# A change to a kernel

A Trainium2 kernel in raw Bass. Each change is traced through the code before it is run; then its result is given, and at the end why.

## The inputs

From the reference program:

~~~python
D_MODEL = 1024
BATCH = 1
SEQ = 256
DEPTH = 2
N_A_LAYERS = DEPTH // 2
N_B_LAYERS = DEPTH - N_A_LAYERS
PLE_DIM = 256
SSM_DIM = D_MODEL
SSM_GROUP_DIM = 16
SSM_GROUPS = SSM_DIM // SSM_GROUP_DIM
SSM_STATE = 64
SSM_CHUNK = 128
N_HEADS = 8
HEAD_DIM = 64
Q_BLOCK = 128
REL_BUCKETS = 32
REL_MAX_EXACT = REL_BUCKETS // 2
REL_MAX_DIST = 128
D_FF = 2816
CONV_WIDTH = 3
NEG_INF = -1e30
EPS = 1e-6
A_HEADS = 8
A_KV_HEADS = 2
A_WIDTH = A_HEADS * HEAD_DIM
A_KV_WIDTH = A_KV_HEADS * HEAD_DIM
IDX_HEADS = 4
IDX_DIM = 64
IDX_SCALE = (IDX_HEADS * IDX_DIM) ** -0.5
TOPK_MAX = 256
POOL_WINDOWS = (2, 4, 8, 16)
POOL_GROUP = 128
POOL_WIDTH = POOL_GROUP * len(POOL_WINDOWS)
EVEN_MIX_WIDTH = A_WIDTH + POOL_WIDTH
EVEN_IN_COLS = A_WIDTH + 2 * A_KV_WIDTH + IDX_HEADS * IDX_DIM + IDX_DIM + IDX_HEADS + POOL_WIDTH
C_HEADS = 16
C_WIDTH = C_HEADS * HEAD_DIM
D_FF_2 = -(-8 * D_MODEL // (3 * 256)) * 256
N_EVEN = (DEPTH + 1) // 2
N_ODD = DEPTH // 2
def setup_inputs(seed=0):
    out = dict(first_inputs(seed))
    for name, value in second_inputs(seed + 1).items():
        if name != "x":
            out[name + "_2"] = value
    return out
def setup_inputs(seed=0):
    import zlib
    import numpy as np
    out = dict(_drawn_inputs(seed))
    spreads = {}
    factors = {'ssm_norm': 3.835,
     'ssm_lambda_re': 8.0,
     'lambda_q1': 3.418,
     'lambda_k1': 4.62,
     'lambda_q2': 2.94,
     'lambda_k2': 4.326,
     'ple_norm': 3.691,
     'ev_q_norm_g_2': 8.0,
     'ev_k_norm_g_2': 8.0}
    for name, (base, spread) in spreads.items():
        noise = np.random.default_rng([zlib.crc32(name.encode()), seed]).standard_normal(out[name].shape)
        drawn = base * np.exp(spread * noise) if base else spread * noise
        out[name] = __import__('jax').numpy.asarray(drawn.astype(out[name].dtype))
    for name, factor in factors.items():
        out[name] = (out[name] * factor).astype(out[name].dtype)
    return out
~~~

## The kernel

This version passes the check below. Parts that the changes do not touch are left out, as marked.

~~~python
import math
from contextlib import ExitStack
import numpy as np
import concourse.bass as bass
from concourse import mybir
P = 128
D = 1024
T = 256
KT = D // P
TT = T // P
FF = 2816
STEPS = FF // (2 * P)
GROUPS, GDIM, STATE = 64, 16, 64
# ... lines 14 to 23 left out
RING = 6
SPLIT = 3
QUARTERS = 4
STAGES = [("w_in", 4), ("glu", 8), ("ffn0", 3 * STEPS), ("ple0", 5), ("kvq", 12), ("wo", 4),
          ("ffn1", 3 * STEPS), ("ple1", 5), ("evin", 7), ("evout", 4), ("ffn2", 3 * STEPS),
          ("qkv", 12), ("out", 4), ("ffn3", 3 * STEPS)]
START, BANK, N_SLOTS, _u = {}, {}, 0, 0
for _name, _n in STAGES:
# ... lines 32 to 41 stand in the diff
COLS, _c = {}, 0
for _name, _n in [("gain", len(GAINS) * KT), ("conv", 2 * 22 * 8), ("dskip", KT), ("qk", 2),
                  ("subln", 1), ("evqk", 2), ("lam", 4), ("pscale", 4), ("ones", P),
                  ("ident", P)]:
    COLS[_name] = (_c, _c + _n)
    _c += _n
N_COLS = _c
MIX = 15264
# ... lines 50 to 60 left out
class Count:
    def __init__(self, sem):
        self.sem, self.n, self.i, self.per = sem, 0, None, 0
# ... lines 64 to 67 left out
    def leave(self, turns):
        assert self.n - self.base == self.per, (self.n - self.base, self.per)
        self.n, self.i = self.base + self.per * turns, None
class Counts:
# ... lines 72 to 77 left out
    def up(self, ins, name):
        c = self.of(name)
        c.n += 1
        ins.then_inc(c.sem, 1)
# ... lines 82 to 84 left out
    def tell(self, name):
        c = self.of(name)
        c.n += 1
        self.eng.sem_inc(c.sem, 1)
    def wait(self, name, k=1):
        c = self.of(name)
        c.n += k
        self.eng.wait_ge(c.sem, c.value())
# ... lines 93 to 96 left out
    def leave(self, turns):
        for name in self.looped:
            self.of(name).leave(turns)
def program(nc, a, out):
# ... lines 101 to 103 left out
    with ctx:
        def sb(name, shape, dt=f32):
            return ctx.enter_context(nc.sbuf_tensor(name, shape, dt))
        ring = sb("ring", [P, RING, 2048])
        with nc.sbuf_tensor("s5_work", [P, 2, SPLIT, 2048], f32) as s5_work:
            pass
        w_hi = sb("w_hi", [P, SPLIT, 2048], f32r)
        w_lo = sb("w_lo", [P, SPLIT, 2048], f32r)
        x = sb("x", [P, KT, T])
        sq = sb("sq", [P, KT, T])
        par = sb("par", [P, N_COLS])
        rstd = sb("rstd", [P, T])
        tok = sb("tok", [P, 4])
        little = sb("little", [P, 8])
        with nc.sbuf_tensor("mix_r", [P, MIX], f32r) as mix_r:
            pass
# ... lines 120 to 126 stand in the diff
        aux = [side[:, i] for i in range(2)]
        eps, neg_lam, sub_g, lam_e = little[:, 0:1], little[:, 1:2], little[:, 2:3], little[:, 3:5]
        def pcol(name, lo=0, n=None):
            s, e = COLS[name]
            return par[:, s + lo:(s + lo + n) if n else e]
        ident, ones = pcol("ident"), pcol("ones")
        def gain(name, m):
            return pcol("gain", GAIN[name] * KT + m, 1)
        sems = {}
        def sem(name):
            if name not in sems:
                sems[name] = ctx.enter_context(nc.semaphore(name))
            return sems[name]
        ring_full = [sem(f"ring_full{i}") for i in range(RING)]
        DMAS = ["par", "x", "s5_par", "s5_mat", "s5_c", "s5_t", "pe0", "pe1", "bias_oh", "bias_w",
                "bias_r", "halves", "causal", "stickmask", "outd"]
        dma = {n: sem(f"dma_{n}") for n in DMAS}
        def carve(*sizes):
            at, views = 0, []
            for shape in sizes:
# ... lines 147 to 152 left out
                views.append(v)
# ... lines 154 to 166 left out
        s_craw, s_cn = halves(flat(s_cs)[:, 2048:4096]), halves(flat(s_sn)[:, 2048:3072], GDIM)
        s_t0, s_t1 = halves(flat(s_sn)[:, 3072:4096], GDIM), halves(ring[:, 0, 0:1024], GDIM)
        s_bt, s_bn = halves(ring[:, 5]), halves(ring[:, 0, 1024:2048], GDIM)
        s_ab = s_in[:, 0].rearrange("p k (a b) -> p k a b", b=32)
        def own(v, h):
            return v[STATE * h:STATE * h + STATE], slice(GDIM * h, GDIM * h + GDIM)
# ... lines 173 to 203 left out
        def hi(name):
            return opnd[SET[name]][:, 0]
        def lo(name):
            return opnd[SET[name]][:, 1]
        block = ctx.enter_context(nc.Block())
        @block.sync
        def _(sp):
            def load(r, slot):
                sp.dma_start(ring[:, r], a["stream"][slot].rearrange("a p n -> (a p) n")).then_inc(ring_full[r], 16)
# ... lines 213 to 219 left out
            def steady(first, turns):
                with sp.Fori(0, turns) as i:
                    for r in range(RING):
                        sp.wait_ge(sem("w_ready"), i * RING + (first - RING + r + 1))
                        load(r, bass.ds(i * RING + (first + r), 1))
            def listed(first, end):
                for s in range(first, end):
                    sp.wait_ge(sem("w_ready"), s - RING + 1)
                    load(s % RING, slice(streamed(s), streamed(s) + 1))
            first = START["qkv"] // RING * RING
            after = first + 3 * RING
            steady(RING, first // RING - 1)
            listed(first, after)
# ... lines 233 to 240 left out
        def _(pool):
            c = Counts(pool, sem)
            def low_part(s, k=0):
                c.wait("w_hi_ready")
                r, b = (s + k) % RING, (s + k) % SPLIT
                for q in range(QUARTERS):
                    cols = slice(q * 2048 // QUARTERS, (q + 1) * 2048 // QUARTERS)
                    ins = nc.gpsimd.tensor_tensor(w_lo[:, b, cols], ring[:, r, cols], w_hi[:, b, cols].bitcast(f32),
                                                  ALU.subtract)
                c.up(ins, "w_ready")
# ... lines 251 to 253 left out
            c.up(nc.gpsimd.memset(s_r[:, :, 0:1], 0.0), "s5_zero")
            for n in range(KT):
                z, m = s_z[:, n % 2], s_m[:, n % 2]
                c.wait("s5_prod", 2)
                if n:
                    c.wait("s5_p", 3)
# ... lines 260 to 266 stand in the diff
                turns = (end - first) // RING
                with pool.Fori(0, turns) as i:
                    c.enter(i, w_hi_ready=RING, w_ready=RING)
                    for k in range(RING):
                        low_part(first, k)
                    c.leave(turns)
                for s in range(first + turns * RING, end):
                    low_part(s)
            low_parts(START["glu"] + SPLIT, START["evout"] + SPLIT)
            c.wait("pool_in", 2)
            src, dst = e_u, e_pb
            for g in range(4):
                wdt = 2 ** g
                c.up_and_wait(nc.gpsimd.tensor_tensor(dst[:, g:, 16:], src[:, g:, 16:], src[:, g:, 16 - wdt:16 + T - wdt],
                                                      ALU.add), "pool_step")
                src, dst = dst, e_pa if g % 2 == 0 else e_pb
# ... lines 283 to 285 left out
                     "pool_step")
            pool.wait_ge(sem("pool_step"), c.of("pool_step").value())
            c.up(nc.gpsimd.tensor_tensor(e_cnt, e_cnt, e_u[:, :, 16:], ALU.subtract), "pooled")
            low_parts(START["evout"] + SPLIT, N_SLOTS)
        @block.scalar
# ... lines 291 to 301 stand in the diff
                while ahead[0] <= min(s, N_SLOTS - 1):
                    high_part(ahead[0])
                    ahead[0] += 1
            def new_operand(name, squares=True):
                for m in range(KT):
                    if squares:
                        c.up(A(sq[:, m], x[:, m], ACT.Square), "sq_ready")
                    c.up(A(hi(name)[:, m], x[:, m], ACT.Copy, scale=gain(name, m)), "hi_ready")
            def from_psum(name, m, src, buf, scale=1.0):
                b = buf[:, m % 2]
                if m >= 2:
                    act.wait_ge(sem("lo_ready"), KT * UNIT[name] + m - 1)
                c.up_and_wait(A(b, src, ACT.Copy, scale=scale), "act_step")
                c.up(A(hi(name)[:, m], b, ACT.Copy), "hi_ready")
            def rms(tokens=False):
                nc.scalar.preload_act_table_set("natural_log_exp_and_others")
                c.wait("ssq")
                c.up_and_wait(A(rstd[:], aux[1][:, 0:T], ACT.Ln, scale=1.0 / D, bias=eps), "act_step")
                c.up(A(rstd[:], rstd[:], ACT.Exp, scale=-0.5), "rstd")
                if tokens:
                    c.up_and_wait(A(tok[:, 2:4], aux[0][:, 0:2], ACT.Ln, scale=1.0 / D, bias=eps), "act_step")
                    c.up(A(tok[:, 2:4], tok[:, 2:4], ACT.Exp, scale=-0.5), "rstd_tok")
            act.dma_start(s_prep, a["s5_par"]).then_inc(dma["s5_par"], 16)
            act.dma_start(s_tmat, a["tmat"]).then_inc(dma["s5_t"], 16)
            act.wait_ge(dma["s5_par"], 16)
            w = s_small
            c.up(A(w[:, 0], s_prep[:, 2], ACT.Exp), "dt")
            c.wait("s5_mu")
            c.up(A(w[:, 8], w[:, 1], ACT.Exp), "mag")
            c.up(A(batch_order(w[:, 9]), pair_order(w[:, 1]), ACT.Exp, scale=2.0), "mag")
            c.wait("s5_turn")
            c.up(A(w[:, 6], w[:, 4], ACT.Sin, scale=TWO_PI), "s5_sc")
            c.up(A(w[:, 7], w[:, 4], ACT.Sin, scale=TWO_PI / 2), "s5_sc")
            act.wait_ge(dma["par"], 16)
            act.wait_ge(dma["x"], 16)
# ... lines 337 to 365 stand in the diff
                c.up_and_wait(A(s_cs[:, q], s_sn[:, q], ACT.Sin, scale=TWO_PI / 2), "s5_sin")
                c.up(A(s_sn[:, q], s_sn[:, q], ACT.Sin, scale=TWO_PI), "s5_sin")
                c.up_and_wait(A(s_cs[:, q], s_cs[:, q], ACT.Square), "s5_sin")
                c.up(A(s_cs[:, q], s_cs[:, q], ACT.Copy, scale=-2.0, bias=1.0), "s5_tables")
            def decay(n):
                if n:
                    c.wait("s5_scan", 2)
# ... lines 373 to 378 stand in the diff
                c.wait("s5_ab_ps")
                c.up(A(s_in[:, 0, r], acc[:, 2 * r:2 * r + 2].rearrange("p a b -> p (a b)"), ACT.Copy), "s5_ab_sb")
            c.wait("k0_ps")
            act.wait_ge(sem("s5_zero"), 2)
            for q in range(4):
                r = slice(32 * q, 32 * q + 32)
                c.up(A(s_k0[r, :, r], side[r, 0, 0:T].rearrange("p (m c) -> p m c", c=32), ACT.Copy), "k0_sb")
            s5_tables(2)
            s5_tables(3)
            def s5_act(m):
# ... lines 389 to 391 left out
                c.up(A(hi("s5")[:, m], b, ACT.Copy), "hi_ready")
# ... lines 393 to 398 left out
            high_parts_to(START["glu"] + 1)
            s5_act(KT - 2)
            s5_act(KT - 1)
            high_parts_to(START["glu"] + 2)
            def operand_tile(name, m):
                c.wait("x_ready")
                c.up(A(sq[:, m], x[:, m], ACT.Square), "sq_ready")
                c.up(A(hi(name)[:, m], x[:, m], ACT.Copy, scale=gain(name, m)), "hi_ready")
            for m in range(KT):
                s = START["glu"] + m
                high_parts_to(s + 2)
                act.wait_ge(sem("mm_done"), s + 1)
                c.up(A(f_gg[:, 0], up[m % 2][:, 1], ACT.Sigmoid), "gated")
                if m == KT - 1:
                    high_parts_to(s + 3)
                operand_tile("ffn0", m)
            def ffn(l, end):
                S = START[f"ffn{l}"]
                def tile(parity, part):
# ... lines 418 to 420 left out
                    c.up(A(opnd[1][:, 0, 2 * parity + part], h_ps, ACT.Copy), "h_hi")
                def slot(k, i=None):
                    if i is None:
                        high_parts_to(S + k + 3)
                    else:
                        high_part(S + k + 3, i)
                    j, part = (0, k) if k < 2 else ((k + 1) // 3, (k - 2) % 3)
                    if part != 2:
                        tile(j % 2, part)
                high_parts_to(S + 2)
                rms()
                for k in range(8):
                    slot(k)
                turns = 4 if end else 3
                with act.Fori(0, turns) as i:
                    c.enter(i, g_ready=4, gated=4, h_raw=4, h_hi=4, w_hi_ready=6)
                    for k in range(8, 14):
                        slot(k, i)
                    c.leave(turns)
                ahead[0] = S + 11 + 6 * turns
                for k in range(8 + 6 * turns, 32):
                    slot(k)
                if end:
                    high_parts_to(S + 34)
                    for m in range(KT):
                        operand_tile(end, m)
            def pe_operand(l):
                act.wait_ge(dma[f"pe{l}"], 16)
                for k in range(2):
                    c.up(A(opnd[1][:, 0, 6 + k], f_pe[:, k], ACT.Copy), "pe_hi")
            def ple(l, ends):
                S = START[f"ple{l}"]
                high_parts_to(S + 3)
                rms()
                for g in range(4):
# ... lines 456 to 458 left out
                    high_parts_to(S + g + 4)
                    for m in (2 * g, 2 * g + 1):
                        operand_tile(ends[0], m)
                for name in ends[1:]:
                    new_operand(name, squares=False)
            def residual(name, S):
                for m in range(KT):
                    high_parts_to(S + m // 2 + (3 if m >= 6 else 2))
                    operand_tile(name, m)
            def head_norms(n, count, raw, sqb, sq_r, first, banks):
                if n < count:
                    if n >= 2:
                        act.wait_ge(sem("qk_ready"), first + n - 1)
                    c.wait("hn_raw")
                    c.up_and_wait(A(sqb[:, n % 2], raw[:, n % 3], ACT.Square), "act_step")
                    if n:
                        act.wait_ge(sem("hn_ssq"), first + n)
                    c.up(A(sq_r[:, 0], sqb[:, n % 2], ACT.Copy), "hn_sq")
                if 1 <= n <= count:
# ... lines 478 to 480 left out
                    act.wait_ge(dve_read, first + n)
                    c.up_and_wait(A(b, banks[(n - 1) % 2], ACT.Ln, scale=1.0 / HD, bias=eps), "hn_ln")
                    c.up(A(b, b, ACT.Exp, scale=-0.5), "hn_rstd")
            def softmax_exp(n, lbuf, st):
# ... lines 485 to 487 left out
                for e in range(2):
                    L = lbuf[:, b].rearrange("p (c k) -> p c k", c=2)[:, e, 0:nk]
                    c.up(A(L, L, ACT.Exp, bias=st[:, 40 + 2 * b + e:41 + 2 * b + e],
                           accum_out=st[:, 44 + 2 * b + e:45 + 2 * b + e]), "exps")
            def attn_copy(n, at, per):
                nk = n % 2 + 1
                c.wait("at_ps")
                src = up[n % 2][:].rearrange("p a t -> p (a t)").rearrange("p (j k q) -> p j k q", j=per, k=4 // per)
                for j in range(per):
                    t = (n // 2) % 2
                    dst = at[:, per * t + j].rearrange("p (k q) -> p k q", k=2)[:, 0:nk, (n % 2) * P:(n % 2) * P + P]
                    c.up(A(dst, src[:, j, 0:nk], ACT.Copy), "at_sb")
            act.dma_start(f_pe[:, 0:2], a["p0"]).then_inc(dma["pe0"], 16)
            pe_operand(0)
            ffn(0, "ple0")
# ... lines 503 to 521 left out
            for n in range(2 * HEADS + 10):
# ... lines 523 to 527 left out
                if n % 2 and 9 <= n < 2 * HEADS + 9:
                    h = (n - 9) // 2
                    c.wait("o_ssq")
                    c.up_and_wait(A(d_q[:, h], aux[h % 2][:, T:2 * T], ACT.Ln, scale=1.0 / P, bias=eps), "o_ln")
# ... lines 532 to 539 left out
                if n == 0:
                    head_norms(8, 8, d_tmp, d_sq, d_sq_r, 0, [aux[0], aux[1]])
            residual("ffn1", START["wo"])
            act.dma_start(f_pe[:, 0:2], a["p1"]).then_inc(dma["pe1"], 16)
            pe_operand(1)
            ffn(1, "ple1")
            ple(1, ["even"])
            S = START["evin"]
            high_parts_to(S + 2)
# ... lines 549 to 553 left out
            rms(True)
            e_relu = e_at.rearrange("p a b -> p (a b)").rearrange("p (q h k) -> p q h k", q=2, h=4)
            for n in range(3 + 1):
                high_parts_to(S + (3, 5, 6, 8)[n])
                if n in (1, 2):
                    nk = P * n
                    c.wait("idx_ps")
                    c.up(A(e_relu[:, n - 1, :, 0:nk], acc[:, 0:4, 0:nk], ACT.Relu), "idx_relu")
                if n == 0:
                    act.wait_ge(dma["halves"], 32)
                    c.up(A(e_half_r, e_half, ACT.Copy), "half_r")
                head_norms(n, 3, e_tmp, e_sq, e_sq_r, 8, [aux[0], aux[1]])
            high_parts_to(S + 9)
            for n in range(8 + 5):
# ... lines 568 to 571 left out
                if n >= 6 and n % 2 == 0:
                    c.wait("pv")
                    h = n // 2 - 3
                    from_psum("mixed", h, aux[h % 2][:, 0:T], e_out)
            for m in range(4):
                c.wait("pool_ps")
                from_psum("mixed", 4 + m, acc[:, m, 0:T], e_out, pcol("pscale", m, 1))
            residual("ffn2", START["evout"])
            ffn(2, "odd")
            S = START["qkv"]
            high_parts_to(S + 2)
# ... lines 583 to 585 left out
            rms(True)
            for t in range(STICK_HALVES):
                if t % 2 == 0:
                    high_parts_to(S + min(t // 2, 12) + 2)
                p = stick_pair(t - 3)
                if p is not None:
# ... lines 592 to 594 left out
                    c.up(A(k_a[:, p % 2], k_z[:, p % 3], ACT.Exp), "a_sb")
                p = stick_pair(t - 1)
                if p is not None:
                    c.wait("z_abs")
                    b = k_t[:, p % 2]
                    c.up_and_wait(A(b, b, ACT.Exp, scale=-1.0), "act_step")
                    c.up(A(b, b, ACT.Ln, bias=1.0), "log1p")
                p = stick_pair(t - 4)
                if p is not None:
                    act.wait_ge(sem("stick_pv"), p + 1)
                    from_psum("stick", p, aux[p % 2][:, 0:T], k_out)
# ... lines 606 to 608 left out
        def _(dve):
# ... lines 610 to 613 left out
            def low_tile(name, m, squares=True):
                c.wait("hi_ready")
                c.up(V.scalar_tensor_tensor(lo(name)[:, m], x[:, m], gain(name, m), hi(name)[:, m].bitcast(f32),
                                            ALU.mult, ALU.subtract), "lo_ready")
                if squares:
                    add_square(m)
            def low_of(name, m, buf):
                c.wait("hi_ready")
                c.up(V.tensor_tensor(lo(name)[:, m], buf[:, m % 2], hi(name)[:, m].bitcast(f32), ALU.subtract),
                     "lo_ready")
# ... lines 624 to 632 left out
            c.up(V.memset(eps, EPS), "eps")
# ... lines 634 to 648 left out
            c.tell("s5_turn")
# ... lines 650 to 656 left out
            def w_low(s):
                c.wait("w_hi_ready")
                c.up(TTo(w_lo[:, s % SPLIT], ring[:, s % RING], w_hi[:, s % SPLIT].bitcast(f32), ALU.subtract), "w_ready")
            def evacuate(s):
                dve.wait_ge(sem("mm_done"), START["w_in"] + s + 1)
                dst = sq[:, 2 * s:2 * s + 2].rearrange("p a (s j) -> p a s j", s=2)
# ... lines 663 to 668 stand in the diff
                step(TTo(s_t1, src, g1, ALU.mult))
                for h in range(2):
                    t0, t1 = own(s_t0, h)[0], own(s_t1, h)[0]
                    (d0, cols), (d1, _) = own(dst0, h), own(dst1, h)
                    c.up(TTo(d0[:, :, cols], t0[:, 0], t1[:, 1], op0), name)
                    c.up(TTo(d1[:, :, cols], t1[:, 0], t0[:, 1], op1), name)
                dve.wait_ge(sem(name), c.of(name).value())
            def turns(g):
                q = slice(8 * g, 8 * g + 8)
                step(TTo(s_cs[:, q], s_tmat.unsqueeze(1).broadcast_to([P, 8, P]),
                         w[:, 5, q].unsqueeze(2).broadcast_to([P, 8, P]), ALU.mult))
# ... lines 680 to 689 stand in the diff
            also(V.tensor_scalar(w[:, 16], w[:, 16], -2.0, 1.0, ALU.mult, ALU.add))
            step(TTo(w[:, 11], w[:, 6], w[:, 8], ALU.mult))
            also(TTo(w[:, 10], w[:, 16], w[:, 8], ALU.mult))
            step(TTo(w[:, 19], w[:, 11], li, ALU.mult))
            also(STT(w[:, 18], w[:, 10], -1.0, lr, ALU.add, ALU.mult))
            step(TTo(w[:, 2], w[:, 11], lr, ALU.mult))
# ... lines 696 to 700 left out
            step(TTo(w[:, 13], w[:, 2], w[:, 17], ALU.mult))
            also(TTo(w[:, 2], w[:, 12], w[:, 11], ALU.mult))
            also(TTo(w[:, 19], w[:, 13], w[:, 11], ALU.mult))
            step(TTo(w[:, 3], w[:, 13], w[:, 10], ALU.mult))
            also(TTo(w[:, 14], w[:, 18], w[:, 19], ALU.subtract))
            step(TTo(w[:, 15], w[:, 2], w[:, 3], ALU.add))
# ... lines 707 to 717 stand in the diff
            c.wait("lam_exp")
            step(TTo(neg_lam, little[:, 4:5], little[:, 3:4], ALU.subtract))
# ... lines 720 to 726 stand in the diff
            complex_product(s5_cm[:, 0, 1], s5_cm[:, 1, 1], s_cn, 14, 15, ALU.subtract, ALU.add, "s5_cm")
            evacuate(2)
            turns(2)
            turns(3)
            w_low(START["glu"])
            evacuate(3)
            def both(table, n):
                return table[:, 4 * n:4 * n + 4].unsqueeze(1).broadcast_to([P, 2, 4, P])
            def s5_products(n):
# ... lines 736 to 741 left out
                bu = acc[:, 2 * b:2 * b + 2].rearrange("p e (i k t) -> p k (e i) t", i=2, k=2)
# ... lines 743 to 757 left out
                z, sn = s_z[:, b], s_sn[:, 4 * n:4 * n + 4]
                c.up(TTo(s_pc[:, b], both(s_cs, n), z, ALU.mult), "s5_p")
                c.up(STT(s_ps[:, b, 0], z[:, 0], -1.0, sn, ALU.mult, ALU.mult), "s5_p")
                c.up(TTo(s_ps[:, b, 1], z[:, 1], sn, ALU.mult), "s5_p")
            def y_bank(m):
                return up[m % 2][:, 0] if m % 4 < 2 else side[:, m % 2, 0:T]
# ... lines 764 to 770 stand in the diff
                c.wait("hi_ready")
                c.up(TTo(lo("s5")[:, m], s_y[:, m % 2], hi("s5")[:, m].bitcast(f32), ALU.subtract), "lo_ready")
            dve.wait_ge(sem("s5_zero"), 2)
            s5_products(0)
            for n in range(KT):
                if n + 1 < KT:
# ... lines 777 to 785 left out
            w_low(START["glu"] + 1)
# ... lines 787 to 790 left out
            for m in range(KT):
                c.wait("gated")
                step(V.tensor_tensor(f_h[:, 0], up[m % 2][:, 0], f_gg[:, 0], ALU.mult))
                c.tell("up_free")
                c.up_and_wait(V.tensor_tensor(x[:, m], x[:, m], f_h[:, 0], ALU.add), "x_ready")
                if m:
                    low_tile("ffn0", m - 1)
            low_tile("ffn0", KT - 1)
            def ffn(l, end):
# ... lines 800 to 805 left out
                def tile(s, k, u, i, n, parity, part):
                    dve.wait_ge(sem("mm_done"), s + k + 1 if i is None else i * 6 + (s + k + 1))
# ... lines 808 to 824 left out
                    else:
                        over_rms(side[:, :, 0:T], u)
                        c.tell("g_ready")
                    c.wait("gated")
                    c.up_and_wait(V.tensor_tensor(h_ps, f_gg[:, 0], val_ps, ALU.mult), "h_raw")
                    hh, hl = opnd[1][:, 0, 2 * parity + part], opnd[1][:, 1, 2 * parity + part]
# ... lines 831 to 833 left out
                for j in range(3):
                    for part in range(2):
                        s = S + part if j == 0 else S + 3 * j - 1 + part
                        tile(s, 0, (up0 + part) % 2, None, 2 * j + part, j % 2, part)
                with dve.Fori(0, 4) as i:
                    c.enter(i, **(dict(dve_step=20, up_free=4, g_ready=4, gated=4, h_raw=4, h_hi=4, h_ready=4) if conv
                                  else dict(up_free=4, g_ready=4, gated=4, h_raw=4, h_hi=4, h_ready=4)))
                    for j in (3, 4):
                        for part in range(2):
                            tile(S + 8, 3 * (j - 3) + part, (up0 + part) % 2, i, 2 * j + part, j % 2, part)
                    c.leave(4)
                for m in range(KT):
                    if m % 2 == 0:
                        c.wait("acc_bank") if m < KT - 2 else dve.wait_ge(sem("mm_done"), S + 33)
                    c.up_and_wait(V.tensor_tensor(x[:, m], x[:, m], acc[:, m // 2, (m % 2) * T:(m % 2) * T + T],
                                                  ALU.add), "x_ready")
                    if m and end:
                        low_tile(end, m - 1)
                if end:
                    low_tile(end, KT - 1)
            def pe_operand():
                for k in range(2):
                    c.wait("pe_hi")
                    c.up(V.tensor_tensor(opnd[1][:, 1, 6 + k], f_pe[:, k], opnd[1][:, 0, 6 + k].bitcast(f32),
                                         ALU.subtract), "pe_ready")
            def ple(l, ends):
# ... lines 860 to 862 left out
                for g in range(4):
                    b = 2 * (g % 2)
                    dve.wait_ge(sem("mm_done"), S + g + 2)
                    over_rms(f_u[:, b:b + 2, 2:258], (u0 + g) % 2)
                    c.tell("ple_u")
                    c.wait("gated")
                    step(V.tensor_tensor(f_c[:, b:b + 2], f_c[:, b:b + 2],
                                         acc[:, g].rearrange("p (a t) -> p a t", a=2), ALU.mult))
                    for e in range(2):
                        m = 2 * g + e
                        c.up_and_wait(V.tensor_tensor(x[:, m], x[:, m], f_c[:, b + e], ALU.add), "x_ready")
                        if m:
                            low_tile(ends[0], m - 1)
                low_tile(ends[0], KT - 1)
                c.tell("mix_free")
                for name in ends[1:]:
                    for m in range(KT):
                        low_tile(name, m, squares=False)
            def residual(name, S, u0):
                for g in range(4):
                    dve.wait_ge(sem("mm_done"), S + g + 1)
                    for e in range(2):
                        m = 2 * g + e
                        c.up_and_wait(V.tensor_tensor(x[:, m], x[:, m], up[(u0 + g) % 2][:, e], ALU.add), "x_ready")
                        if m:
                            low_tile(name, m - 1)
                    c.tell("up_free")
                low_tile(name, KT - 1)
            def values(s, u, dst, n):
                dve.wait_ge(sem("mm_done"), s + 1)
                for t in range(TT):
                    step(V.tensor_scalar(dst[:, t], up[u][:, t, 0:n], tok[:, 2 + t:3 + t], None, ALU.mult))
            def head_raw(n, s, u, tmp):
                dve.wait_ge(sem("mm_done"), s + 1)
# ... lines 897 to 955 left out
            for n in range(2 * HEADS + 10):
# ... lines 957 to 969 left out
                if n % 2 and n >= 11:
                    h = (n - 11) // 2
                    dve.wait_ge(sem("o_norm"), h + 1)
                    c.wait("hi_ready")
                    c.up(V.scalar_tensor_tensor(lo("diff")[:, h], sq[:, h], sub_g, hi("diff")[:, h].bitcast(f32),
                                                ALU.mult, ALU.subtract), "lo_ready")
# ... lines 976 to 982 left out
            dve.wait_ge(sem("mm_done"), S + 1)
# ... lines 984 to 989 left out
            def even_normed(n):
                c.wait("hn_rstd")
                src = e_tmp[:, n % 3].rearrange("p (a t) -> p a t", a=2)
                bc = e_sq[:, n % 2].rearrange("p (a t) -> p a t", a=2)
                if n == 0:
                    c.up_and_wait(V.scalar_tensor_tensor(e_k, src[:, 0], pcol("evqk", 0, 1), bc[:, 0],
                                                         ALU.mult, ALU.mult), "qk_ready")
                else:
                    c.up_and_wait(V.scalar_tensor_tensor(e_q[:, 2 * n - 2:2 * n], src, pcol("evqk", 1, 1), bc,
                                                         ALU.mult, ALU.mult), "qk_ready")
            def pooled_slot(g):
                dve.wait_ge(sem("mm_done"), S + 6 + g)
# ... lines 1002 to 1029 left out
            dve.wait_ge(sem("mm_done"), S + 3)
# ... lines 1031 to 1054 left out
            def stick_projection(i):
                kind, g, u = STICK_ORDER[i][0], int(STICK_ORDER[i][1]), (u0 + i) % 2
                if kind == "v":
                    values(S + i, u, k_v[:, :, g * 256:(g + 1) * 256], 256)
                    c.tell("up_free")
                else:
                    dve.wait_ge(sem("mm_done"), S + i + 1)
                    over_rms((k_k if kind == "k" else k_q)[:, 2 * g:2 * g + 2], u)
                c.tell("stick_qkv")
            dve.wait_ge(dma["stickmask"], 32)
            mask = k_mask.unsqueeze(1).broadcast_to([P, 2, 384])
            for t in range(STICK_HALVES):
# ... lines 1067 to 1074 left out
                if p is not None:
                    c.wait("remain")
                    z = heads(k_z[:, p % 3])
                    c.up(V.tensor_tensor(z, z, acc[:, 2:4, 0:384], ALU.subtract), "log_a")
                p = stick_pair(t - 1)
                if p is not None:
# ... lines 1081 to 1083 left out
                    c.up_and_wait(V.scalar_tensor_tensor(heads(k_z[:, p % 3]), acc[:, 0:2, 0:384], HD ** -0.5, mask,
# ... lines 1085 to 1095 left out
        def _(pe):
            c = Counts(pe, sem)
            MM = nc.tensor.matmul
            used = [0]
            def slot_ready(s, i=None):
                pe.wait_ge(sem("w_ready"), s + 1 if i is None else i * 6 + (s + 1))
            def bank(i=None, loop_uses=0):
                u = used[0]
                used[0] += 1
                if u >= 2:
                    pe.wait_ge(sem("up_free"), u - 1 if i is None else i * 4 + (u - 1))
                return up[u % 2]
            def three(o, l_hi, l_lo, r_hi, r_lo, start, stop):
                MM(o, l_hi, r_hi, start=start, stop=False, skip_group_check=True)
                MM(o, l_lo, r_hi, start=False, stop=False, skip_group_check=True)
                return MM(o, l_hi, r_lo, start=False, stop=stop, skip_group_check=True)
            def up_slot(name, s, i=None, fresh=False, tiles=2):
                slot_ready(s, i)
                o = bank(i)
                b = s % SPLIT
                for k in range(KT):
                    if fresh:
                        c.wait("hi_ready")
                        c.wait("lo_ready")
                    for m in range(tiles):
                        w = slice((2 * k + m) * P, (2 * k + m + 1) * P)
                        ins = three(o[:, m], w_hi[:, b, w], w_lo[:, b, w], hi(name)[:, k], lo(name)[:, k],
                                    k == 0 and m == 0, k == KT - 1)
                c.up(ins, "mm_done")
            def begin_slot(s):
                slot_ready(s)
                return bank()
            def slot_part(name, s, o, ks, fresh=True):
                b = s % SPLIT
                for k in ks:
                    if fresh:
                        c.wait("hi_ready")
                        c.wait("lo_ready")
                    for m in range(2):
                        w = slice((2 * k + m) * P, (2 * k + m + 1) * P)
                        ins = three(o[:, m], w_hi[:, b, w], w_lo[:, b, w], hi(name)[:, k], lo(name)[:, k],
                                    k == 0 and m == 0, k == KT - 1)
                if ks[-1] == KT - 1:
                    c.up(ins, "mm_done")
            def token_slot(name, s, fresh=False):
                slot_ready(s)
                o = bank()
                b = s % SPLIT
                for k in range(KT):
                    if fresh:
                        c.wait("hi_ready")
                        c.wait("lo_ready")
                    for t in range(TT):
                        w = slice(2 * k * P, (2 * k + 2) * P)
                        q = slice(t * P, (t + 1) * P)
                        ins = three(o[:, t], hi(name)[:, k, q], lo(name)[:, k, q], w_hi[:, b, w], w_lo[:, b, w],
                                    k == 0 and t == 0, k == KT - 1)
                c.up(ins, "mm_done")
            def down_slot(s, ops, first, last, i=None, each=False, added=None):
                slot_ready(s, i)
                b = s % SPLIT
                for m in range(KT):
                    if added is not None and m % 2 == 0:
                        pe.wait_ge(sem("x_ready"), added + m + 2)
                    for k in range(2):
                        w = slice((8 * k + m) * P, (8 * k + m + 1) * P)
                        ins = three(acc[:, m // 2, (m % 2) * T:(m % 2) * T + T], w_hi[:, b, w], w_lo[:, b, w],
                                    opnd[1][:, 0, ops + k], opnd[1][:, 1, ops + k],
                                    first and k == 0 and m % 2 == 0, last and k == 1)
# ... lines 1165 to 1167 left out
            def rms(tokens=False, adds=KT - 1):
                c.wait("sq_sum", adds)
                ins = MM(aux[1][:, 0:T], ones, sq[:, 0], start=True, stop=True)
                if tokens:
                    for t in range(TT):
                        ins = MM(aux[0][:, t:t + 1], sq[:, 0, t * P:(t + 1) * P], ones[:, 0:1], start=True, stop=True)
                c.up(ins, "ssq")
            pe.wait_ge(dma["par"], 16)
# ... lines 1176 to 1182 stand in the diff
                    o = acc[:, 2 * r + m // 4, (m % 4) * P:(m % 4) * P + P]
                    ins = nc.tensor.transpose(o, s_in[:, 1, r, m * P:(m + 1) * P], ident)
# ... lines 1185 to 1193 stand in the diff
                for m in range(KT):
# ... lines 1195 to 1200 stand in the diff
                    for q in range(4):
                        ins = MM(side[32 * q:32 * q + 32, 0, 32 * m:32 * m + 32], s_bt[:, r, 4 * m + q],
                                 s5_cm[:, r, 0, 4 * m + q], start=(r == 0), stop=(r == 1),
                                 tile_position=(0, 32 * q), skip_group_check=True)
            c.up(ins, "k0_ps")
            def s5_in(n):
# ... lines 1207 to 1211 left out
                for s in range(2):
                    for i in range(2):
                        for r in range(2):
                            for e in range(2):
# ... lines 1216 to 1218 left out
                                ins = MM(acc[:, q, at:at + P], s_in[rows, s, r, m * P:(m + 1) * P],
                                         sq[rows, m, s * P:(s + 1) * P], start=(s == 0 and i == 0 and r == 0),
                                         stop=(s == 1), skip_group_check=True)
                c.up(ins, "s5_bu")
            def s5_out(n):
                M, b = n // 2, n % 2
                def bank(i):
                    return up[i][:, 0] if M % 2 == 0 else side[:, i, 0:T]
                if b == 0:
                    if M >= 2:
                        c.wait("s5_ysum", 2)
                    for i in range(2):
                        MM(bank(i)[:, 0:P], s_k0[:, 2 * M + i], sq[:, 2 * M + i, 0:P], start=True, stop=False,
                           skip_group_check=True)
                c.wait("s5_p", 3)
                for i in range(2):
                    for k, v in enumerate((s_pc[:, n % 2, 0], s_pc[:, n % 2, 1], s_ps[:, n % 2, 1],
                                           s_ps[:, n % 2, 0])):
                        for odd in range(2):
                            for e in range(2):
                                q = 2 * b + e
                                pair, cols = 4 * (2 * M + i) + q, slice(32 * q, 32 * q + 32)
                                o = bank(i)[cols, P:T] if odd else bank(i)[cols, 1:P]
                                rhs = v[:, 2 * e + i] if odd else v[:, 2 * e + i, 0:P - 1]
                                ins = MM(o, s5_cm[:, k % 2, 1 - odd, pair], rhs, start=False, stop=(k == 3),
                                         tile_position=(0, 32 * q), skip_group_check=True)
# ... lines 1245 to 1250 left out
            for n in range(KT):
# ... lines 1252 to 1255 left out
                if n == KT - 1:
                    c.wait("s5_ysum", 2)
                    o = begin_slot(START["glu"])
                    slot_part("s5", START["glu"], o, range(4))
                s5_out(n)
            S = START["glu"]
            slot_part("s5", S, o, range(4, KT))
            for m in range(1, KT):
                up_slot("s5", S + m)
            def ffn(l, name):
                S = START[f"ffn{l}"]
                assert used[0] == BANK[f"ffn{l}"]
                up_slot(name, S, fresh=True)
                rms()
                up_slot(name, S + 1)
                up_slot(name, S + 2)
                up_slot(name, S + 3)
                def down(s, parity, first=False, last=False, i=None, each=False):
                    c.wait("h_ready", 2)
                    ins = down_slot(s, 2 * parity, first, last, i, each)
                    c.up(ins, "mm_done")
                down(S + 4, 0, first=True)
                up_slot(name, S + 5)
                up_slot(name, S + 6)
                down(S + 7, 1)
                with pe.Fori(0, 4) as i:
                    c.enter(i, h_ready=4, mm_done=6)
                    for k in (0, 3):
                        up_slot(name, S + 8 + k, i)
                        up_slot(name, S + 9 + k, i)
# ... lines 1286 to 1289 left out
            def ple(l):
# ... lines 1291 to 1294 left out
                c.up(ins, "mm_done")
                for g in range(4):
                    up_slot(f"ple{l}", S + g + 1, fresh=(g == 0))
                    if g == 0:
                        rms()
            def head_stats(n, sq_r, half_r, banks):
# ... lines 1301 to 1304 left out
                MM(banks[n % 2], half_r, sq_r[:, 0], start=True, stop=False, skip_group_check=True)
                c.up(MM(banks[n % 2], half_r, sq_r[:, 1], start=False, stop=True, skip_group_check=True), "hn_ssq")
# ... lines 1307 to 1317 left out
            def head_values(h, o, v, at, rows):
                MM(o[:, 0:T], v[:, 0], at[:, 0:T], start=True, stop=False, skip_group_check=True)
                return MM(o[:, P:T], v[:, 1], at[:, T + P:2 * T], start=False, stop=True, skip_group_check=True)
            ffn(0, "ffn0")
# ... lines 1322 to 1332 left out
            c.wait("hi_ready", 8)
            c.wait("lo_ready", 8)
# ... lines 1335 to 1425 left out
            for n in range(8 + 4):
# ... lines 1427 to 1434 left out
                if n >= 5 and n % 2:
                    h = (n - 5) // 2
                    pe.wait_ge(sem("at_sb"), at0 + 4 * (h + 1))
                    if h >= 2:
                        pe.wait_ge(sem("hi_ready"), KT * UNIT["mixed"] + h - 1)
# ... lines 1440 to 1459 left out
            def stick_half(i, half, o):
                b, token = (S + i) % SPLIT, STICK_ORDER[i][0] == "v"
                for k in range(4 * half, 4 * half + 4):
                    if i == 0:
                        c.wait("hi_ready")
                        c.wait("lo_ready")
                    for m in range(2):
                        first, last = k == 0 and m == 0, k == KT - 1
# ... lines 1468 to 1498 left out
            def stick_values(p):
                c.wait("a_sb")
                pe.wait_ge(sem("stick_qkv"), 1 + STICK_ORDER.index(f"v{p // 2}"))
                if p >= 2:
                    pe.wait_ge(sem("hi_ready"), KT * UNIT["stick"] + p - 1)
# ... lines 1504 to 1556 left out
def _stream(i):
    s = [_up(c) for c in _pieces(i["ssm_w_in"][0])]
    glu = i["ssm_w_glu"][0]
# ... lines 1560 to 1568 left out
    kv, wq = i["kv_w"], i["attn_w_q"][0]
# ... lines 1570 to 1657 left out
~~~

## The check

Each version is built for the chip and then run in the instruction-level simulator with its race detector on. The run must end, and the outputs must be finite and agree with the reference within bounds. A version can fail by a data race, a semaphore race, a deadlock, NaN or inf, wrong values, a read of memory that it has not written, or a refusal by the build. The simulator fills memory that was never written with NaN and refuses most reads of bytes that still belong to an earlier tile.

## Change 1, to the kernel above

~~~diff
--- before.py
+++ after.py
@@ -32,10 +32,10 @@
     START[_name], BANK[_name] = N_SLOTS, _u
     N_SLOTS += _n
     _u += {"ffn": 2 * STEPS, "ple": 4}.get(_name[:3], _n)
-UNITS = ["ssm", "s5", "ffn0", "ple0", "kv", "q", "diff", "ffn1", "ple1", "even", "mixed", "ffn2",
+UNITS = ["s5", "ffn0", "ple0", "kv", "q", "diff", "ffn1", "ple1", "even", "mixed", "ffn2",
          "odd", "stick", "ffn3"]
 UNIT = {n: i for i, n in enumerate(UNITS)}
-SET = dict(ssm=1, s5=1, ffn0=0, ple0=0, kv=1, q=0, diff=1, ffn1=0, ple1=0, even=1, mixed=1,
+SET = dict(s5=1, ffn0=0, ple0=0, kv=1, q=0, diff=1, ffn1=0, ple1=0, even=1, mixed=1,
            ffn2=0, odd=0, stick=1, ffn3=0)
 GAINS = ["ssm", "ffn0", "ple0", "kv", "q", "ffn1", "ple1", "even", "ffn2", "odd", "ffn3"]
 GAIN = {n: i for i, n in enumerate(GAINS)}
@@ -120,7 +120,10 @@
         mix = sb("mix", [P, MIX])
         with nc.sbuf_tensor("s5_cm", [P, 2, 2, PAIRS, 32], f32) as s5_cm:
             pass
-        opnd = [sb(f"opnd{i}", [P, 2, KT, T], f32r) for i in range(2)]
+        opnd = [sb("opnd0", [P, 2, KT, T], f32r)]
+        with nc.sbuf_tensor("ssm_x", [P, KT, T], f32) as ssm_x:
+            pass
+        opnd.append(sb("opnd1", [P, 2, KT, T], f32r))
         acc = ctx.enter_context(nc.psum_tensor("acc", [P, 4, 512], f32))
         up = [ctx.enter_context(nc.psum_tensor(f"up{i}", [P, 2, T], f32)) for i in range(2)]
         side = ctx.enter_context(nc.psum_tensor("side", [P, 2, 512], f32))
@@ -260,7 +263,7 @@
                 c.up(nc.gpsimd.tensor_tensor(z[:, 0], z[:, 0], m[:, 1], ALU.add), "s5_sum")
                 c.up(nc.gpsimd.tensor_tensor(z[:, 1], m[:, 0], z[:, 1], ALU.subtract), "s5_sum")
             first = START["glu"] + 2
-            c.wait("w_hi_ready", first)
+            c.wait("w_hi_ready", first - START["glu"])
             c.wait("w_ready", first)
             low_part(first)
             def low_parts(first, end):
@@ -291,11 +294,11 @@
         def _(act):
             c = Counts(act, sem)
             A = nc.scalar.activation
-            ahead = [0]
+            ahead = [START["glu"]]
             def high_part(s, i=None):
                 dyn = 0 if i is None else i
                 act.wait_ge(ring_full[s % RING], dyn * 16 + 16 * (s // RING + 1))
-                if s >= SPLIT:
+                if s >= START["glu"] + SPLIT:
                     act.wait_ge(sem("mm_done"), dyn * RING + (s - SPLIT + 1))
                 c.up(A(w_hi[:, s % SPLIT], ring[:, s % RING], ACT.Copy), "w_hi_ready")
             def high_parts_to(s):
@@ -337,29 +340,9 @@
             act.dma_start(s_in[:, 1], a["s5_b"].rearrange("p r m t -> p r (m t)")).then_inc(dma["s5_mat"], 16)
             act.dma_start(s_craw, a["s5_c"]).then_inc(dma["s5_c"], 16)
             for m in range(KT):
-                c.up(A(hi("ssm")[:, m], x[:, m], ACT.Copy, scale=gain("ssm", m)), "hi_ready")
-            high_parts_to(0)
+                c.up(A(ssm_x[:, m], x[:, m], ACT.Copy, scale=gain("ssm", m)), "ssm_ready")
             for m in range(KT):
                 c.up(A(sq[:, m], x[:, m], ACT.Square), "sq_ready")
-            high_parts_to(2)
-            for r in range(2):
-                c.wait("s5_bt_ps")
-                src = acc[:, 2 * r:2 * r + 2].rearrange("p a (b c) -> p (a b) c", c=32)
-                if r == 0:
-                    act.wait_ge(sem("w_ready"), 1)
-                for h in range(2):
-                    part, cols = own(src, h)
-                    c.up(A(own(s_bn, h)[0][:, r], part[:, :, cols], ACT.Copy, scale=1.0 - 2.0 * r), "s5_bn")
-                c.up(A(s_bt[:, r], src, ACT.Copy, scale=1.0 - 2.0 * r), "s5_bt")
-            c.wait("lam_sum")
-            c.up(A(lam_e, aux[1][:, 0:2], ACT.Exp), "lam_exp")
-            c.wait("eps")
-            rms()
-            high_parts_to(3)
-            act.wait_ge(dma["s5_c"], 16)
-            for h in range(2):
-                part, cols = own(s_craw, h)
-                c.up(A(own(s_cn, h)[0], part[:, :, :, cols], ACT.Copy), "s5_cn")
             def s5_tables(g):
                 q = slice(8 * g, 8 * g + 8)
                 c.wait("s5_frac")
@@ -373,6 +356,22 @@
                 src = w[:, 9, 4 * n:4 * n + 4].unsqueeze(2).broadcast_to([P, 4, P - 1])
                 c.up(A(s_r[:, :, 1:P], src, ACT.Copy), "s5_r")
             s5_tables(0)
+            c.wait("s5_bt_ps", 2)
+            b_ps = [acc[:, 2 * r:2 * r + 2].rearrange("p a (b c) -> p (a b) c", c=32) for r in range(2)]
+            for r in range(2):
+                for h in range(2):
+                    part, cols = own(b_ps[r], h)
+                    c.up(A(own(s_bn, h)[0][:, r], part[:, :, cols], ACT.Copy, scale=1.0 - 2.0 * r), "s5_bn")
+            c.wait("lam_sum")
+            c.up(A(lam_e, aux[1][:, 0:2], ACT.Exp), "lam_exp")
+            c.wait("eps")
+            rms()
+            for r in range(2):
+                c.up(A(s_bt[:, r], b_ps[r], ACT.Copy, scale=1.0 - 2.0 * r), "s5_bt")
+            act.wait_ge(dma["s5_c"], 16)
+            for h in range(2):
+                part, cols = own(s_craw, h)
+                c.up(A(own(s_cn, h)[0], part[:, :, :, cols], ACT.Copy), "s5_cn")
             s5_tables(1)
             high_parts_to(START["glu"])
             for r in range(2):
@@ -663,6 +662,7 @@
                 src = up[s % 2][:].rearrange("p a (j s) -> p a s j", s=2)
                 r = by_parity(rstd[:]).unsqueeze(1).broadcast_to([P, 2, 2, P])
                 c.up_and_wait(TTo(dst, src, r, ALU.mult), "up_free")
+                c.tell("w_ready")
             def complex_product(dst0, dst1, src, f0, f1, op0, op1, name):
                 g0, g1 = (w[:, f].unsqueeze(1).unsqueeze(3).broadcast_to([P, 2, PAIRS, GDIM]) for f in (f0, f1))
                 also(TTo(s_t0, src, g0, ALU.mult))
@@ -680,10 +680,9 @@
                 step(V.tensor_scalar(s_sn[:, q], s_cs[:, q], ROUND, -ROUND, ALU.add, ALU.add))
                 step(TTo(s_sn[:, q], s_cs[:, q], s_sn[:, q], ALU.subtract))
                 c.tell("s5_frac")
-            dve.wait_ge(dma["x"], 16)
-            for m in range(KT):
-                low_tile("ssm", m, squares=False)
-            w_low(0)
+            dve.wait_ge(dma["s5_t"], 16)
+            turns(0)
+            turns(1)
             c.wait("mag", 2)
             c.wait("s5_sc", 2)
             step(TTo(w[:, 16], w[:, 7], w[:, 7], ALU.mult))
@@ -707,11 +706,6 @@
             c.wait("sq_ready", KT)
             for h in (4, 2, 1):
                 c.up_and_wait(TTo(sq[:, 0:h], sq[:, 0:h], sq[:, h:2 * h], ALU.add), "sq_sum")
-            w_low(1)
-            w_low(2)
-            dve.wait_ge(dma["s5_t"], 16)
-            turns(0)
-            turns(1)
             c.wait("s5_clear", 2)
             c.wait("s5_bn", 4)
             complex_product(s_ab[:, 0], s_ab[:, 1], s_bn, 10, 11, ALU.add, ALU.subtract, "s5_ab")
@@ -720,7 +714,6 @@
             step(V.tensor_scalar(neg_lam, neg_lam, -LAM_INIT, None, ALU.add))
             c.wait("rstd")
             evacuate(0)
-            w_low(3)
             c.wait("s5_cn", 2)
             complex_product(s5_cm[:, 0, 0], s5_cm[:, 1, 0], s_cn, 12, 13, ALU.subtract, ALU.add, "s5_cm")
             evacuate(1)
@@ -764,7 +757,7 @@
             def s5_output(m):
                 dve.wait_ge(sem("s5_y"), 2 * (m // 2) + 2)
                 if m >= 2:
-                    dve.wait_ge(sem("lo_ready"), KT + m - 1)
+                    dve.wait_ge(sem("lo_ready"), KT * UNIT["s5"] + m - 1)
                 c.up(STT(by_parity(s_y[:, m % 2]), sq[:, m].rearrange("p (s j) -> p s j", s=2), pcol("dskip", m, 1),
                          y_bank(m).rearrange("p (s j) -> p s j", s=2), ALU.mult, ALU.add), "s5_ysum")
             def s5_low(m):
@@ -1176,7 +1169,17 @@
             c.wait("lam_prod")
             c.up(MM(aux[1][:, 0:2], ones, tok[:, 0:2], start=True, stop=True), "lam_sum")
             S = START["w_in"]
-            up_slot("ssm", S, fresh=True)
+            def whole_slot(s, fresh=False):
+                pe.wait_ge(ring_full[s], 16)
+                o = bank()
+                for k in range(KT):
+                    if fresh:
+                        c.wait("ssm_ready")
+                    for m in range(2):
+                        ins = MM(o[:, m], ring[:, s, (2 * k + m) * P:(2 * k + m + 1) * P], ssm_x[:, k],
+                                 start=(k == 0 and m == 0), stop=(k == KT - 1), skip_group_check=True)
+                c.up(ins, "mm_done")
+            whole_slot(S, fresh=True)
             pe.wait_ge(dma["s5_mat"], 16)
             for r in range(2):
                 for m in range(KT):
@@ -1185,9 +1188,8 @@
                 c.up(ins, "s5_bt_ps")
             c.wait("lam_exp")
             rms(adds=3)
-            up_slot("ssm", S + 1)
-            up_slot("ssm", S + 2)
-            up_slot("ssm", S + 3)
+            whole_slot(S + 1)
+            whole_slot(S + 2)
             c.wait("s5_ab", 4)
             c.wait("s5_bt", 2)
             for r in range(2):
@@ -1195,6 +1197,7 @@
                     o = acc[:, 2 * r + m // 4, (m % 4) * P:(m % 4) * P + P]
                     ins = nc.tensor.transpose(o, s_ab[:, r, 4 * m:4 * m + 4].rearrange("p a b -> p (a b)"), ident)
                 c.up(ins, "s5_ab_ps")
+            whole_slot(S + 3)
             c.wait("s5_cm", 4)
             for m in range(KT):
                 for r in range(2):
~~~

### Trace

1. The hunks, in order:
   - UNITS and SET lose "ssm", so every UNIT index drops by one.
   - A view `ssm_x` [P, KT, T] f32 is taken and released between opnd0 and opnd1.
   - Pool's first `w_hi_ready` wait becomes 2.
   - ACT's `ahead` starts at slot 4, and the `mm_done` wait applies from slot 7.
   - ACT writes `ssm_x` with `ssm_ready`. The s_bn, lam_e, rms, s_bt and s_cn work moves behind `s5_tables(0)`.
   - `evacuate` gains `c.tell("w_ready")`. DVE loses `low_tile("ssm")` and `w_low(0..3)`, and `turns(0)`, `turns(1)` move earlier.
   - The `lo_ready` base in `s5_output` becomes `KT * UNIT["s5"]`.
   - PE gets `whole_slot` on ring and `ssm_x`. The fourth slot moves behind the s_ab transposes.

2. Unit counters. ACT no longer makes 8 `hi_ready` increments, DVE no longer makes 8 `lo_ready`, and PE's removed fresh slot no longer waits for 8 of each. UNIT["s5"] is now 0, so `s5_output(2)` waits for `lo_ready` 1, the release of `s_y[:, 0]`. It was 9 before with 8 ssm increments, so it denotes the same event. The `KT * UNIT[...]` waits for mixed and stick drop by 8 with their producers. Closed.

3. Address of `ssm_x`. opnd0 and opnd1 are each 2*8*256*4 = 16384 bytes. `s5_cm` is 2*2*32*32*4 = 16384 with 32 pairs (four groups of eight), so it covers exactly opnd0. `ssm_x` needs 8192 bytes at the address opnd1 then takes, which is `opnd1[:, 0]`. No space is added, and `s5_cm` does not meet `ssm_x`.
   Could `hi("s5")` overwrite `ssm_x` while PE reads it? The last reader is `whole_slot(S + 3)`. `s5_act` consumes y that DVE forms after `s5_y`, and PE issues those matmuls after `whole_slot(S + 3)`. The Trainium skill's page "TensorE: Matmul & The Clock Gate" says matmuls complete in program order. Closed.

4. First write of `ssm_x`: ACT signals `ssm_ready` after each m, and PE waits once per k while `fresh`, 8 waits in all. The later slots need no new wait. `ring[:, s]` is covered by `pe.wait_ge(ring_full[s], 16)` for s = 0..3. Both operands are f32 in SBUF, the output is f32 in `up` (2*256*4 = 2048 bytes, one bank), and each matmul has 256 columns. `start` is true only at k = 0, m = 0. At m = 1 the bits are clear, so the write overwrites, and the remaining k accumulate. The weight columns `(2*k+m)*P` match `up_slot`. A full f32 product replaces the three split products, so the values should agree.

5. `up` banks. Uses 0..3 go through `bank()`: slot 2 needs `up_free` 1 and slot 3 needs `up_free` 2. `evacuate` still waits for `mm_done` s+1 and issues one `up_free`. The bank count is unchanged.

6. `w_ready`. DVE's order is evacuate(0), (1), (2), w_low(4), evacuate(3), w_low(5). The count after each is 1, 2, 3, 4, 5, 6. PE's `slot_ready(4)` needs 5, by when w_low(4) is done. Pool waits for 6 before adding, so no two engines race on the value.
   The tell runs on the sequencer. Could it pass its work? `c.up_and_wait(..., "up_free")` stands before it, so the evacuation has completed, and VectorE is FIFO, so w_low(4) has too.

7. Value 4 is reached by w_low(4) before evacuate(3). SP loads slot 9 into ring 3 on `w_ready >= 4`. Could that overwrite slot 3 while `whole_slot(S + 3)` reads it? The first loads (lines 213 to 219) are left out. However, `s_bt` lies in `ring[:, 5]` and is read by the k0 matmuls, and slot 5 takes the same ring entry. DVE and ACT use slot 5 only later, so its load has to follow those reads for the data to be right, and SP reaches `steady` after that load. The k0 matmuls follow `whole_slot(S + 3)` on PE. On that inference slot 9 is late enough, though the line itself is not visible. The same gate protects `s_bn` in ring 0 from slot 6.

8. `w_hi_ready`. ACT's slots 4, 5, 6 give 1, 2, 3. DVE's `w_low(4)` waits for 1 and `w_low(5)` for 2. Pool waits for 2, then `low_part(6)` waits for 3. Later waits and the loops are relative to these counts. Slots 4, 5, 6 use `w_hi` entries 1, 2, 0, which no earlier slot uses now. Slot 7 reuses entry 1 and waits for `mm_done` 5, which is slot 4. Closed.

9. `s_bn` into ring 0. The old guard `w_ready >= 1` is gone. The new one is `c.wait("s5_bt_ps", 2)`. PE signals it from transposes issued after `whole_slot(S)`, so the ring 0 reads are complete. DVE writes `s_t1` in ring 0 after `s5_bn` 4, which follows the same signal. Closed.

10. acc lifetime. ACT now reads `b_ps` twice, with rms between. PE rewrites acc only after `c.wait("s5_ab", 4)` and `c.wait("s5_bt", 2)`, and `s5_bt` rises after each second read. The `aux[1]` rewrite by rms follows `lam_exp`. Both banks are ordered.

11. Early turns. `turns(0)` and `turns(1)` cover 16 pairs, flat 0..2047 of s_cs and s_sn. `s_craw` is s_cs 2048..4095, `s_cn` is s_sn 2048..3071, `s_t0` is s_sn 3072..4095, so all are disjoint. `s_tmat` has its `s5_t` wait first. Is `w[:, 5]` written by then? No visible later line writes it, and its neighbour `w[:, 4]` is complete by `s5_turn`. Lines 634 to 648, 650 to 656 and 696 to 700 are left out, as is the carve that places `s_prep`. This remains the least certain spot. `s5_tables(0)` and (1) each take one `s5_frac` for those turns.

12. Cycle check.
   - ACT: ssm_x, squares, tables(0) on DVE's turns, `s5_bt_ps` from PE, lam_e, rms on `ssq`, s_bt, s_cn.
   - PE: slot 0, transposes, `lam_exp`, `sq_sum` 3, `ssq`, slots 1 and 2, the latter on evacuate(0), then s_ab, slot 3 on evacuate(1).
   - DVE: turns, constants, sq sums, `s5_bn` 4, s_ab, `lam_exp`, `rstd`, evacuate(0), `s5_cn`, first s5_cm product, evacuate(1).
   
   evacuate(1) needs only slot 1, and s_ab needs neither slot 2 nor 3. evacuate(2) waits for slot 2 only, and evacuate(3) comes after slot 3, which needs evacuate(1). `s5_tables(0)` does not wait on PE. No cycle.

13. Removed `dve.wait_ge(dma["x"], 16)`. DVE's first read of sq waits for `sq_ready` 8, which ACT gives after its own wait on x, and the additions into x come later still. Closed. `sq` itself is overwritten by evacuate(0) only after `rstd`, which follows the `ssq` matmul that reads it.

14. Weighing. No fault is found in the printed lines. The riskiest new access is PE's direct read of ring 3 beside `w_ready` reaching 4 early. It is closed by PE's order before the k0 reads of `s_bt` in ring 5, which gate SP. The remaining doubt is in the unprinted placement of `w[:, 5]` and the carved views. The forecast is a pass.

Verdict before the run: it passes the check (chance of passing: 82 in 100).

### Result

The version passed the check.

## Why change 1 passed

A near version deadlocked:

~~~text
DeadlockException: Deadlock detected!
simulate(): machine quiescent with 51 timeline(s) still parked — deadlock:
  core 0 I-12618: parked on SemWait { wait: SyncWait { sync_type: semaphore, id: 123, ant_name: Some("w_ready"), wait_mode: sem_ge_reg, wait_value: None, wait_reg: Some("SP_tmp_72") }, receive_overhead_ns: 0 }
  core 0 I-2318: parked on SemWait { wait: SyncWait { sync_type: semaphore, id: 192, ant_name: Some("lo_ready"), wait_mode: sem_ge_imm, wait_value: Some(9), wait_reg: None }, receive_overhead_ns: 7 }
[cut]
~~~

From that version to this one:

~~~diff
--- before.py
+++ after.py
@@ -758,5 +758,5 @@
                 dve.wait_ge(sem("s5_y"), 2 * (m // 2) + 2)
                 if m >= 2:
-                    dve.wait_ge(sem("lo_ready"), KT + m - 1)
+                    dve.wait_ge(sem("lo_ready"), KT * UNIT["s5"] + m - 1)
                 c.up(STT(by_parity(s_y[:, m % 2]), sq[:, m].rearrange("p (s j) -> p s j", s=2), pcol("dskip", m, 1),
                          y_bank(m).rearrange("p (s j) -> p s j", s=2), ALU.mult, ALU.add), "s5_ysum")
~~~

The change removes the eight `hi_ready` and eight `lo_ready` increments of the ssm operand, so every absolute wait on those counters must move with them. The easiest one to miss is in `s5_output`, because its base was the literal `KT` and did not come from `UNIT`. With "ssm" gone from `UNITS`, `UNIT["s5"]` is 0, and `dve.wait_ge(sem("lo_ready"), KT * UNIT["s5"] + m - 1)` asks for 1 at m = 2. That is the increment of `s5_low(0)`, the last reader of `s_y[:, 0]`, which is about to be rewritten.

The near version kept `KT + m - 1`, which is 9 at m = 2. The message shows I-2318 parked on `lo_ready` with `wait_value: Some(9)`. DVE itself issues the `lo_ready` increments. Before the third `s5_output`, only `s5_low(0)` and `s5_low(1)` can have run, so the count is at most 2 and DVE waits on its own later work. The SP wait on `w_ready` is likely a consequence: progress stops and no ring slot is freed. The message does not name that link.

The deciding rule is code arithmetic: a wait value must count only increments that are still issued before it. The waits written as `KT * UNIT[name]` for "mixed" and "stick" followed the list by themselves.

The trace in hindsight. The forecast was right. Step 2 decided it: it recounted the wait as 1 where it had been 9, and tied both values to the same release of `s_y[:, 0]`. The near version's deadlock confirms that count. 

Step 7 inferred the gate on the ring 3 load, and so on the ring 0 loads, from `s_bt` in `ring[:, 5]`; SP's first loads are left out. Step 11 left the writer of `w[:, 5]` open. The pass settles both for the simulator's run only, not for a chip. Step 14 named ring 3 as the riskiest access, a different place from the one the near version exposes, though step 2 had closed that one.

To carry over. When a change removes a producer stage from a shared cumulative semaphore, recompute every absolute wait on it, above all those whose base is a literal such as `KT` that does not follow the stage list.
